# A change to a kernel

A Trainium2 kernel in Tile for eight cores. Each change is traced through the code before it is run; then its result is given, and at the end why.

## The inputs

From the reference program:

~~~python
D_MODEL = 1024
BATCH = 1
SEQ = 1024
DEPTH = 1
CHUNK = 64
Q_BLOCK = 128
HEAD_DIM_RWKV = 64
RWKV_DIM = D_MODEL // 2
RWKV_HEADS = RWKV_DIM // HEAD_DIM_RWKV
DECAY_LORA = 64
ICLR_LORA = 64
GATE_LORA = 160
GN_EPS = 64e-5
MLA_HEADS = D_MODEL // 128
Q_LORA = 384
KV_LORA = 256
QK_NOPE = 64
QK_ROPE = 32
V_HEAD = 64
QK_HEAD = QK_NOPE + QK_ROPE
ROPE_THETA = 10000.0
D_FF = 2752
LN_EPS = 1e-5
RMS_EPS = 1e-6
ALPHA = (2.0 * DEPTH) ** 0.25
BETA = (8.0 * DEPTH) ** -0.25
SHIFT_COLS = 3 * RWKV_DIM + DECAY_LORA + ICLR_LORA + GATE_LORA
MLA_COLS = Q_LORA + KV_LORA + QK_ROPE
IN_COLS = SHIFT_COLS + MLA_COLS + 2 * D_MODEL
kernel_name = "hybrid_rwkv7_mla_macaron_deepnorm"
_first_inputs = setup_float32
~~~

The reference program's inputs, by name, type and shape, before any split over the cores:

~~~text
x: bfloat16 [1, 1024, 1024]
ffn1_w1: bfloat16 [1, 1024, 2752]
ffn1_w3: bfloat16 [1, 1024, 2752]
ffn1_w2: bfloat16 [1, 2752, 1024]
ln1_g: bfloat16 [1, 1024]
ln1_b: bfloat16 [1, 1024]
w_in: bfloat16 [1, 1024, 4544]
mu_shift: bfloat16 [1, 1824]
w0: bfloat16 [1, 512]
w_decay_up: bfloat16 [1, 64, 512]
a0: bfloat16 [1, 512]
w_iclr_up: bfloat16 [1, 64, 512]
w_gate_up: bfloat16 [1, 160, 512]
k_k: bfloat16 [1, 512]
k_a: bfloat16 [1, 512]
r_k: bfloat16 [1, 8, 64]
gn_g: bfloat16 [1, 512]
gn_b: bfloat16 [1, 512]
q_norm_g: bfloat16 [1, 384]
w_q_up: bfloat16 [1, 384, 768]
kv_norm_g: bfloat16 [1, 256]
w_kv_up: bfloat16 [1, 256, 1024]
w_up_rwkv: bfloat16 [1, 512, 1024]
w_up_mla: bfloat16 [1, 512, 1024]
w_o: bfloat16 [1, 1024, 1024]
ln2_g: bfloat16 [1, 1024]
ln2_b: bfloat16 [1, 1024]
ffn2_w1: bfloat16 [1, 1024, 2752]
ffn2_w3: bfloat16 [1, 1024, 2752]
ffn2_w2: bfloat16 [1, 2752, 1024]
ln3_g: bfloat16 [1, 1024]
ln3_b: bfloat16 [1, 1024]
~~~

## The kernel

This version passes the check below. Parts that the changes do not touch are left out, as marked.

~~~python
import numpy as np
import ml_dtypes
import concourse.bass as bass
from concourse import mybir
from concourse.replica_groups import get_hbm_peer
from concourse.libnrt import PhysicalAddress, logical_to_physical_core_id, get_dma_mask_from_physical
BF = mybir.dt.bfloat16
F32 = mybir.dt.float32
AF = mybir.ActivationFunctionType
OP = mybir.AluOpType
AX = mybir.AxisListType
POOL = mybir.EngineType.Pool
G8 = [list(range(8))]
D = 1024
FF = 2752
FH = FF // 2
ALPHA = 2.0 ** 0.25
SHIFT = 1824
MLA0 = 1824
# ... lines 20 to 26 stand in the diff
        "ffn1_w1": (None, None, "hbm"),
# ... lines 28 to 30 left out
def _consts():
# ... lines 32 to 36 left out
    def put(name, a):
        a = np.asarray(a, np.float32)
        cols[name] = (sum(p.shape[1] for p in parts), a.shape[1])
        parts.append(a)
    put("bones", (i // 64 == j // 64))
    put("cen", np.eye(n) - (i // 64 == j // 64) / 64.0)
    su, iu = (i < j), (i <= j)
    put("maskcb", np.concatenate([su, iu], 1))
# ... lines 45 to 51 stand in the diff
    mr = np.zeros((n, 64))
    mr[0, :] = -1e30
    put("amaskr", mr)
# ... lines 55 to 65 left out
def kernel(tc, ins, outs):
    nc = tc.nc
    V, S, T, P = nc.vector, nc.scalar, nc.tensor, nc.gpsimd
# ... lines 69 to 74 left out
    I = {k: (ins[k][0] if ins[k].shape[0] == 1 else ins[k]) for k in ins}
    with (
# ... lines 77 to 83 stand in the diff
        def load(t, o, src, nk, ncol):
            v = t[:, o:o + nk * ncol].rearrange("p (k f) -> p k f", k=nk)
            nc.sync.dma_start(out=v, in_=src)
            return v
# ... lines 88 to 94 stand in the diff
        xp = sb.tile([128, D], BF, name="xp", tag="q1")
        ident_t = sb.tile([128, 128], BF, name="ident_t")
        nc.sync.dma_start(out=xo[:], in_=I["x"][bass.ds(par_ * 128, 128), :])
        S.dma_start(out=ident_t[:], in_=id_d[:, :])
        nc.sync.dma_start(out=xp[:], in_=I["x"][bass.ds(128 - par_ * 128, 128), :])
        ident = ident_t[:]
# ... lines 101 to 112 left out
        def C(name):
            a, w = ccol[name]
            return cst[:, a:a + w]
# ... lines 116 to 121 left out
        prm_rows = {}
        for n in ("k_k", "k_a", "r_k", "gn_g", "gn_b", "q_norm_g", "kv_norm_g"):
            src = I[n]
            if n == "r_k":
                src = src.rearrange("h n -> (h n)")
            rows = src.shape[0] // 128
# ... lines 128 to 134 stand in the diff
        nc.sync.dma_start(out=ctab[:], in_=core_d[bass.ds(pid, 1), :, :].rearrange("o p f -> (o p) f"))
# ... lines 136 to 142 left out
        lnp = {}
        def load_ln(n):
            for s in ("g", "b"):
                t = sb.tile([128, D], BF, name="lnp_" + s)
                nc.sync.dma_start(out=t[:], in_=I["%s_%s" % (n, s)].partition_broadcast(128))
                lnp[n + s] = t
        load_ln("ln1")
        win = I["w_in"].rearrange("(k p) f -> p k f", p=128)
        wA = chunk(win[:, :, MLA0:MLA0 + 512], 8, 512)
        s2 = slot()
        wB = load(s2, 0, win[:, :, MLA0 + 512:MLA0 + 672], 8, 160)
        wqu = load(s2, 1280, I["w_q_up"].rearrange("(k p) f -> p k f", p=128), 3, 768)
# ... lines 155 to 166 left out
        wkvu = load(s3, 0, I["w_kv_up"].rearrange("(k p) f -> p k f", p=128), 2, D)
# ... lines 168 to 170 left out
        def rsqrt(out, in_, w, eps):
            t = wk.tile([128, 8], F32, name="rs_t")
            V.tensor_scalar(t[:, 0:w], in_, 1.0, eps, OP.mult, OP.add)
            P.tensor_tensor(out, t[:, 0:w], nh1[:].to_broadcast([128, w]), OP.pow)
        epsg = sb.tile([128, 1], F32, name="epsg")
        P.memset(epsg[:], 64e-5)
        c8l2 = sb.tile([128, 1], F32, name="c8l2")
# ... lines 178 to 202 stand in the diff
        hT = sb.tile([128, 11, 256], BF, name="ffn1_hT", tag="t7")
        j0 = 0
        for a, b, nco in f1:
            for c0 in range(0, nco, 256):
                nw = min(256, nco - c0)
                pa, pb = psum(), psum()
                for w, pt in ((a, pa), (b, pb)):
                    for j in range((nw + 127) // 128):
                        m = min(128, nw - j * 128)
                        for k in range(8):
# ... lines 213 to 237 stand in the diff
                cc.remote_dma(prx[:], pbf[:], remote_sem=cc.sems[0], pid=peer.peer_pid,
                              routing_id=peer.peer_routing_id, dma_engine_mask=peer.peer_dma_mask)
            cc.wait_inc(cc.sems[0], 16, acquire=[prx[:]])
        prm = sb.tile([128, 64], F32, name="prm")
# ... lines 242 to 247 left out
        omu = sb.tile([128, 15], F32, name="omu")
# ... lines 249 to 252 left out
        V.tensor_scalar(der[:, 4:8], prm[:, ka0:ka0 + 4], -0.5, 1.0, OP.mult, OP.add)
        rmask = sb.tile([128, 4, 128], BF, name="rmask")
        P.memset(rmask[:], 1.0)
# ... lines 256 to 283 stand in the diff
        halo = sb.tile([128, 8], BF, name="halo")
        V.tensor_copy(halo[:], hT1[:, :, 128])
        halos = sb.tile([128, 8, 8], BF, name="halos")
        with tc.collective(replica_groups=G8, shared_outs=[halos[:]], sems=1, stream="halo") as cc:
            (recv,) = cc.sems
            cc.remote_dma_broadcast_einops(halos[:], halo[:], remote_sem=recv, repeat="R p f -> S p R f")
            cc.wait_inc(recv, 16, acquire=[halos[:]])
        hsel = sb.tile([128, 8, 8], F32, name="hsel")
        V.tensor_tensor(hsel[:], halos[:], ctab[:, 32:40].unsqueeze(2).to_broadcast([128, 8, 8]), OP.mult)
# ... lines 293 to 320 stand in the diff
        def shift(dst, src, m, mrow):
            t = wk.tile([128, 128], F32, name="sh_t", bufs=4)
# ... lines 323 to 344 stand in the diff
        V.tensor_tensor(kkr[:], kf[:], bc("k_k"), OP.mult)
        S.activation(flat(ksq), flat(kkr), AF.Square)
        lo = sb.tile([128, 3, 128], F32, name="lo")
        pc = psum()
# ... lines 349 to 354 stand in the diff
        V.tensor_scalar(flat(rn), pn[:], 1e-24, None, OP.max)
        S.activation(flat(rn), flat(rn), AF.Ln, scale=65536.0)
        S.activation(flat(rn), flat(rn), AF.Exp, scale=-0.5, bias=c8l2[:])
# ... lines 358 to 382 left out
        V.tensor_tensor_scan(flat(Lc), flat(rmask), flat(lw), 0.0, OP.mult, OP.add)
        eL = sb.tile([128, 4, 129], F32, name="eL")
        P.memset(eL[:, :, 0:1], 1.0)
# ... lines 386 to 393 stand in the diff
        V.tensor_tensor(flat(fk), flat(fk), flat(kf), OP.mult)
        CR = sb.tile([128, 4, 2, 2, 128], BF, name="CR")
        P.memset(CR[0:64, :, 1], 0.0)
# ... lines 397 to 400 left out
        for par in range(2):
            ps_ = slice(par * 64, par * 64 + 64)
            V.tensor_tensor(CR[ps_, :, par, 0, :], kk[ps_], eL[ps_, :, 0:128], OP.mult)
# ... lines 404 to 410 stand in the diff
            for j in range(4):
                p = psum()
# ... lines 413 to 425 stand in the diff
        for g in range(2):
            level(0, g)
# ... lines 428 to 434 stand in the diff
                T.transpose(p[:, i * 128:(i + 1) * 128], Dt[g][:, i, :], ident)
            S.copy(flat(Dm[g]), p[:, 0:512])
        tok = {}
        def token_major(n, src):
            ptt = psum(BF, 1024)
            for j in range(4):
                T.transpose(ptt[:, j * 128:(j + 1) * 128], src[:, j, :], ident)
            t = sb.tile([128, 512], BF, name="tok_" + n)
# ... lines 443 to 449 stand in the diff
                h = 4 * g + i
                j, par = h // 2, h % 2
                T.matmul(p[:, i * 128:i * 128 + 64], lhsT=CR[:, j, par, 0, :], rhs=ident[:, par * 64:par * 64 + 64],
# ... lines 453 to 455 left out
            S.activation(X[:, 4 * g:4 * g + 4].rearrange("p h f -> p (h f)"), p[:], AF.Copy, scale=-1.0)
# ... lines 457 to 469 stand in the diff
                T.matmul(pt[:], lhsT=ident, rhs=flat(Dt[g]), start=True, stop=False)
                for i in range(4):
                    T.matmul(pt[:, i * 128:(i + 1) * 128], lhsT=Z[g][:, i, :], rhs=Dt[g][:, i, :], start=False, stop=(i == 3))
                if l < 5:
                    nm = wk.tile([128, 4, 128], BF, name="Dm%d" % g)
                    pd = psum()
                    T.matmul(pd[:], lhsT=ident, rhs=flat(Dm[g]), start=True, stop=False)
# ... lines 477 to 485 stand in the diff
        W = sb.tile([128, 8, 128], BF, name="W")
# ... lines 487 to 493 stand in the diff
        for g in range(2):
# ... lines 495 to 501 stand in the diff
            for i in range(4):
# ... lines 503 to 505 left out
            (S.copy if g == 0 else V.tensor_copy)(W[:, 4 * g:4 * g + 4].rearrange("p h f -> p (h f)"), pw2[:])
        bT, kT, dP = ft("bT", BF), ft("kT", BF), ft("dP", BF)
# ... lines 508 to 515 stand in the diff
        P.memset(msg[:], 0.0)
# ... lines 517 to 528 left out
        for par in range(2):
# ... lines 530 to 616 stand in the diff
            mx = wk.tile([128, 8], F32, name="mx", bufs=4)
# ... lines 618 to 624 stand in the diff
                    T.matmul(ps_s[:, w - 64:w], lhsT=C("amaskl")[0:96, :], rhs=C("amaskr")[0:96, :], start=False,
# ... lines 626 to 629 left out
                pss.append((ps_s, c0, w))
            if len(pss) == 2:
# ... lines 632 to 654 stand in the diff
            cc.wait_inc(recv, 16, acquire=[orc[:]])
        pg = psum()
        for j in range(4):
# ... lines 658 to 664 stand in the diff
        rk2 = ft("rk2", BF)
# ... lines 666 to 672 stand in the diff
        P.tensor_tensor(gT[:], gT[:], bc("gn_g"), OP.mult)
        RB = ft("RB", BF)
# ... lines 675 to 679 left out
        pRv = pR[:].rearrange("p (j t) -> p j t", j=4)
# ... lines 681 to 708 stand in the diff
                    T.matmul(p[:, i * 128:(i + 1) * 128], lhsT=wum[:, k, d:d + 128], rhs=oT[:, k, :],
# ... lines 710 to 731 left out
        S.activation(flat(yr), flat(yr), AF.Exp, scale=-0.5)
# ... lines 733 to 736 left out
        for g in range(2):
            p = psum()
            for i in range(4):
                d = (4 * g + i) * 128
                for k in range(4):
# ... lines 742 to 751 stand in the diff
                         start=(k == 0), stop=(k == 7))
        u2 = sb.tile([128, D], F32, name="u")
        for c in range(2):
# ... lines 755 to 771 stand in the diff
# ... lines 772 to 784 left out
        for c in range(6):
            a, b, nco = f2[c]
            pa, pb = psum(), psum()
            for w, pt in ((a, pa), (b, pb)):
                for j in range((nco + 127) // 128):
                    m = min(128, nco - j * 128)
# ... lines 791 to 803 stand in the diff
                T.matmul(po[h][:], lhsT=hT[0:m, j, :], rhs=w2c[j // 4][0:m, j % 4, h * 512:(h + 1) * 512],
                         start=(j == 0), stop=(j == 21))
        u3 = sb.tile([128, D], F32, name="u")
# ... lines 807 to 820 stand in the diff
# ... lines 821 to 823 left out
                cc.remote_dma(evv[rank // 4][:, rank % 4, :], ot[:], remote_sem=cc.sems[0], pid=pa0.pnc,
                              routing_id=pa0.rid, dma_engine_mask=get_dma_mask_from_physical(arm.pa.phys, p0))
                if rank == 0:
                    tot = sum(get_dma_mask_from_physical(logical_to_physical_core_id(base + r, node), p0).bit_count()
                              for r in range(8))
                    cc.wait_inc(cc.sems[0], tot, acquire=evv)
        sent = V.memset(ot[:, 0:1], 0.0)
        ov = outs[0][0].rearrange("(r p) f -> p r f", p=128)
        for q in range(2):
            st = nc.sync.dma_start(out=ov[:, 4 * q:4 * q + 4, :], in_=evv[q])
            tc.add_manual_dep(st.ins, sent.ins.name, mybir.DependencyInfo(mybir.DependencyClass.Sync, mybir.DependencyReason.DATA),
                              reason="store after the send")
~~~

## The check

Each version is built for the chip and then run in the instruction-level simulator with its race detector on. The run must end, and the outputs must be finite and agree with the reference within bounds. A version can fail by a data race, a semaphore race, a deadlock, NaN or inf, wrong values, a read of memory that it has not written, or a refusal by the build. The simulator fills memory that was never written with NaN and refuses most reads of bytes that still belong to an earlier tile. Tile gives a tile its slot at its first write; tiles of one tag take their slots in the order in which the code first writes them, while other ready work may be reordered; a deadlock over slots is found when the kernel is built.

## Change 1, to the kernel above

~~~diff
--- before.py
+++ after.py
@@ -20,7 +20,7 @@
 GATE0 = 2496
 EM05 = float(np.exp(-0.5))
 SCALE = 96.0 ** -0.5
-WBUFS = 5
+WBUFS = 9
 def input_shard_spec():
     return {
         "x": (None, ("core_a", "core_b"), None),
@@ -45,7 +45,7 @@
     for l in range(7):
         b = 1 << l
         m = (i // (2 * b) == j // (2 * b)) & ((i // b) % 2 == 0) & ((j // b) % 2 == 1)
-        put("lv%d" % l, -1.0 * m)
+        put("lv%d" % l, -1.0 * (m if l in (0, 6) else m.T))
     ml = np.zeros((n, n))
     ml[0, :64] = 1.0
     put("amaskl", ml)
@@ -77,7 +77,7 @@
         tc.sbuf_pool(name="sb", bufs=1) as sb,
         tc.sbuf_pool(name="wp", bufs=WBUFS) as wp,
         tc.sbuf_pool(name="wk", bufs=2) as wk,
-        tc.psum_pool(name="ps", bufs=8) as pp,
+        tc.psum_pool(name="ps", bufs=4) as pp,
     ):
         def slot():
             return wp.tile([128, 4096], BF, name="wchunk", tag="w")
@@ -88,7 +88,9 @@
         def chunk(src, nk, ncol):
             return load(slot(), 0, src, nk, ncol)
         def psum(dt=F32, n=512):
-            return pp.tile([128, n], dt, name="psA", tag="a", bufs=8)
+            return pp.tile([128, n], dt, name="psA", tag="a", bufs=4)
+        def psm(dt=F32, n=512):
+            return pp.tile([128, n], dt, name="psM", tag="m", bufs=4)
         def flat(t):
             return t[:].rearrange("p j t -> p (j t)")
         xo = sb.tile([128, D], BF, name="xo", tag="q0")
@@ -128,7 +130,7 @@
             nc.sync.dma_start(out=prow[r0:r0 + rows, :], in_=src.rearrange("(r f) -> r f", f=128))
             prm_rows[n] = (r0, rows)
             r0 += rows
-        brow = sb.tile([1, 2, 512], BF, name="brow")
+        brow = sb.tile([1, 2, 512], BF, name="brow", tag="r2")
         nc.sync.dma_start(out=brow[:, 0, :], in_=I["w0"].rearrange("(r f) -> r f", r=1))
         nc.sync.dma_start(out=brow[:, 1, :], in_=I["a0"].rearrange("(r f) -> r f", r=1))
         ctab = sb.tile([128, 40], F32, name="ctab")
@@ -178,25 +180,28 @@
         P.memset(c8l2[:], 8.0 * float(np.log(2.0)))
         nh1 = sb.tile([128, 1], F32, name="nh1")
         P.memset(nh1[:], -0.5)
-        def ln_stats(u, eps):
+        def layer_norm(u, n, eps, out, tail=None):
             st = wk.tile([128, 2, 6], F32, name="ln_st")
             for c in range(2):
                 V.bn_stats(st[:, c, :], u[:, c * 512:(c + 1) * 512])
             ag = wk.tile([128, 2], F32, name="ln_ag")
             V.bn_aggr(ag[:], st[:].rearrange("p a b -> p (a b)"))
-            rs = wk.tile([128, 2], F32, name="ln_rs")
-            rsqrt(rs[:, 0:1], ag[:, 1:2], 1, eps)
-            V.scalar_tensor_tensor(rs[:, 1:2], ag[:, 0:1], -1.0, rs[:, 0:1], OP.mult, OP.mult)
-            return rs
-        def ln_apply(u, rs, n, out, c):
-            sl = slice(c * 256, (c + 1) * 256)
-            E = P if c == 3 else V
-            S.activation(u[:, sl], u[:, sl], AF.Identity, bias=rs[:, 1:2], scale=rs[:, 0:1])
-            E.tensor_tensor(u[:, sl], u[:, sl], lnp[n + "g"][:, sl], OP.mult)
-            E.tensor_tensor(out[:, sl], u[:, sl], lnp[n + "b"][:, sl], OP.add)
+            rs = wk.tile([128, 1], F32, name="ln_rs")
+            rsqrt(rs[:], ag[:, 1:2], 1, eps)
+            sls = [slice(c * 256, (c + 1) * 256) for c in range(4)]
+            for c in (0, 3, 1, 2):
+                V.scalar_tensor_tensor(u[:, sls[c]], u[:, sls[c]], ag[:, 0:1], lnp[n + "g"][:, sls[c]], OP.subtract, OP.mult)
+            for c in (0, 3, 1, 2):
+                if c == 3:
+                    S.activation(u[:, sls[c]], u[:, sls[c]], AF.Identity, scale=rs[:])
+                    P.tensor_tensor(out[:, sls[c]], u[:, sls[c]], lnp[n + "b"][:, sls[c]], OP.add)
+                else:
+                    V.scalar_tensor_tensor(out[:, sls[c]], u[:, sls[c]], rs[:], lnp[n + "b"][:, sls[c]], OP.mult, OP.add)
+                if tail:
+                    tail(c, sls[c])
         xT = sb.tile([128, 8, 256], BF, name="xT", tag="t4")
         for i, src in enumerate((xo, xp)):
-            pt = psum(BF, 1024)
+            pt = psm(BF, 1024)
             for k in range(8):
                 T.transpose(pt[:, k * 128:(k + 1) * 128], src[:, k * 128:(k + 1) * 128], ident)
             (V.tensor_copy if i == 0 else S.copy)(xT[:, :, i * 128:(i + 1) * 128], pt[:].rearrange("p (k t) -> p k t", k=8))
@@ -213,25 +218,25 @@
                             T.matmul(pt[0:m, j * 256:(j + 1) * 256], lhsT=w[:, k, c0 + j * 128:c0 + j * 128 + m],
                                      rhs=xT[:, k, :], start=(k == 0), stop=(k == 7))
                 m, n = min(128, nw), (nw + 127) // 128
-                si = wk.tile([128, 512], F32, name="ffn_si", tag="si", bufs=2)
+                si = wk.tile([128, 512], F32, name="ffn_si", tag="si", bufs=3)
                 S.activation(si[0:m, 0:n * 256], pa[0:m, 0:n * 256], AF.Silu)
                 V.tensor_tensor(hT[0:m, j0:j0 + n, :].rearrange("p j t -> p (j t)"), si[0:m, 0:n * 256],
                                 pb[0:m, 0:n * 256], OP.mult)
                 j0 += n
-        def ffn1_out(t0):
-            po = [psum(), psum()]
+        def ffn1_out(t0, last=True):
+            po = [psm(), psm()]
             for j in range(11):
                 m = 96 if j == 10 else 128
                 for h in range(2):
                     T.matmul(po[h][:], lhsT=hT[0:m, j, t0:t0 + 128], rhs=w2c[j // 4][0:m, j % 4, h * 512:(h + 1) * 512],
-                             start=(j == 0), stop=(j == 10))
+                             start=(j == 0), stop=(last and j == 10))
             return po
         pq = ffn1_out(128)
         pbf = sb.tile([128, D], BF, name="pbf", tag="q2")
         S.copy(pbf[:, 0:512], pq[0][:])
         V.tensor_copy(pbf[:, 512:1024], pq[1][:])
         prx = sb.tile([128, D], BF, name="prx", tag="q3")
-        po = ffn1_out(0)
+        po = ffn1_out(0, last=False)
         with tc.collective(replica_groups=G8, shared_outs=[prx[:]], sems=1, stream="pair") as cc:
             for arm in tc.SwitchCoreId([POOL], n=128):
                 peer = get_hbm_peer(arm.pa)
@@ -256,28 +261,30 @@
         P.memset(rmask[:, :, 0:1], 0.0)
         for q in range(1, 4):
             P.memset(wgu[q * 32:q * 32 + 32, 1, :], 0.0)
+        for h in range(2):
+            T.matmul(po[h][:], lhsT=ident, rhs=prx[:, h * 512:(h + 1) * 512], start=False, stop=True)
         u = sb.tile([128, D], F32, name="u")
         for c in range(2):
             sl = slice(c * 512, (c + 1) * 512)
-            V.scalar_tensor_tensor(u[:, sl], prx[:, sl], 0.5 / ALPHA, xo[:, sl], OP.mult, OP.add)
-        for c in range(2):
-            sl = slice(c * 512, (c + 1) * 512)
-            V.scalar_tensor_tensor(u[:, sl], po[c][:], 0.5 / ALPHA, u[:, sl], OP.mult, OP.add)
+            V.scalar_tensor_tensor(u[:, sl], po[c][:], 0.5 / ALPHA, xo[:, sl], OP.mult, OP.add)
         h1 = sb.tile([128, D], F32, name="h1")
         h1b = sb.tile([128, D], BF, name="h1b")
         h1l = sb.tile([128, D], BF, name="h1l", tag="m0")
         hT1 = sb.tile([128, 8, 129], BF, name="hT1")
         lT1 = sb.tile([128, 8, 128], BF, name="lT1", tag="m1")
-        rs = ln_stats(u, 1e-5 / ALPHA ** 2)
-        pth, ptl = psum(BF, 1024), psum(BF, 1024)
-        for c in (3, 0, 1, 2):
+        def tail(c, sl):
+            S.copy(h1b[:, sl], h1[:, sl])
+        layer_norm(u, "ln1", 1e-5 / ALPHA ** 2, h1, tail)
+        for c in (0, 3, 1, 2):
             sl = slice(c * 256, (c + 1) * 256)
-            ln_apply(u, rs, "ln1", h1, c)
-            S.copy(h1b[:, sl], h1[:, sl])
             (P if c == 3 else V).tensor_tensor(h1l[:, sl], h1[:, sl], h1b[:, sl], OP.subtract)
-        for c in range(8):
-            T.transpose(pth[:, c * 128:(c + 1) * 128], h1b[:, c * 128:(c + 1) * 128], ident)
-        V.tensor_copy(hT1[:, :, 1:129], pth[:].rearrange("p (k t) -> p k t", k=8))
+        pth = [psm(BF, 512), psm(BF, 512)]
+        ptl = psum(BF, 1024)
+        for c in (0, 1, 6, 7, 2, 3, 4, 5):
+            o = (c % 4) * 128
+            T.transpose(pth[c // 4][:, o:o + 128], h1b[:, c * 128:(c + 1) * 128], ident)
+        V.tensor_copy(hT1[:, 0:4, 1:129], pth[0][:].rearrange("p (k t) -> p k t", k=4))
+        S.copy(hT1[:, 4:8, 1:129], pth[1][:].rearrange("p (k t) -> p k t", k=4))
         for c in range(8):
             T.transpose(ptl[:, c * 128:(c + 1) * 128], h1l[:, c * 128:(c + 1) * 128], ident)
         S.copy(flat(lT1), ptl[:])
@@ -293,28 +300,17 @@
         hs1 = sb.tile([128, 8], F32, name="hs1")
         V.tensor_reduce(hs1[:], hsel[:].rearrange("p r k -> p k r"), AX.X, OP.add)
         V.tensor_copy(hT1[:, :, 0], hs1[:])
-        latf = sb.tile([128, 5, 128], BF, name="lath")
-        latl = sb.tile([128, 5, 128], BF, name="latl")
-        lsq = sb.tile([128, 5, 128], BF, name="lsq")
-        pl = [psum() for _ in range(5)]
-        for s, src in enumerate((hT1[:, :, 1:129], lT1[:])):
+        latf = sb.tile([128, 5, 128], BF, name="lath", tag="g0")
+        latl = sb.tile([128, 5, 128], BF, name="latl", tag="g1")
+        lsq = sb.tile([128, 5, 128], BF, name="lsq", tag="g2")
+        pl = [psm() for _ in range(4)] + [psum()]
+        def lat_pass(s, src):
             for j in range(5):
                 w, c = (wA, j * 128) if j < 4 else (wB, 0)
                 for k in range(8):
                     T.matmul(pl[j][:, 0:128], lhsT=w[:, k, c:c + 128], rhs=src[:, k, :],
                              start=(s == 0 and k == 0), stop=(s == 1 and k == 7))
-        pk = psum()
-        for s, src in enumerate((hT1[:, :, 1:129], lT1[:])):
-            for k in range(8):
-                T.matmul(pk[:, 0:32], lhsT=src[:, k, :], rhs=wB[:, k, 128:160],
-                         start=(s == 0 and k == 0), stop=(s == 1 and k == 7))
-        ng0 = prm_rows["q_norm_g"][0]
-        for j in range(5):
-            sl = pl[j][:, 0:128]
-            g = prm[:, ng0 + j:ng0 + j + 1]
-            S.activation(latf[:, j, :], sl, AF.Identity, scale=g)
-            V.scalar_tensor_tensor(latl[:, j, :], sl, g, latf[:, j, :], OP.mult, OP.subtract)
-            S.activation(lsq[:, j, :], sl, AF.Square)
+        lat_pass(0, hT1[:, :, 1:129])
         def proj(w, c0, m, dst):
             for k in range(8):
                 T.matmul(dst, lhsT=w[:, k, c0:c0 + m], rhs=hT1[:, k, :], start=(k == 0), stop=(k == 7))
@@ -323,22 +319,31 @@
             S.activation(t[0:m, :], src[:, 1:129], AF.Identity, scale=omu[0:m, mrow:mrow + 1])
             V.scalar_tensor_tensor(dst, src[:, 0:128], prm[0:m, mrow:mrow + 1], t[0:m, :], OP.mult, OP.add)
         def ft(name, dt=F32):
-            if name in ("gT", "bg", "RB"):
+            if name in ("gT", "bg", "RB", "eN"):
                 return sb.tile([128, 4, 128], dt, name=name)
             if dt is BF:
-                return sb.tile([128, 4, 128], dt, name="b_" + name, tag="b1", bufs=12)
-            return sb.tile([128, 4, 128], dt, name="f_" + name, tag="f2", bufs=7)
+                return sb.tile([128, 4, 128], dt, name="b_" + name, tag="b1", bufs=10)
+            return sb.tile([128, 4, 128], dt, name="f_" + name, tag="f2", bufs=5)
         def bc(name):
             r, n = prm_rows[name]
             return prm[:, r:r + n].unsqueeze(2).to_broadcast([128, n, 128])
-        def proj4(n, row):
+        def proj4(n, row, slow=False):
             t = ft("p_" + n, BF)
+            if slow:
+                t1, t2 = ft("t1"), ft("t2")
             for jj in range(2):
                 pr = psum()
                 for j in range(2):
                     proj(wrkv[n], (2 * jj + j) * 128, 128, pr[:, j * 129:(j + 1) * 129])
                 for j in range(2):
-                    shift(t[:, 2 * jj + j, :], pr[:, j * 129:(j + 1) * 129], 128, row + 2 * jj + j)
+                    i, src = 2 * jj + j, pr[:, j * 129:(j + 1) * 129]
+                    if slow:
+                        S.activation(t1[:, i, :], src[:, 1:129], AF.Identity, scale=omu[:, row + i:row + i + 1])
+                        S.activation(t2[:, i, :], src[:, 0:128], AF.Identity, scale=prm[:, row + i:row + i + 1])
+                    else:
+                        shift(t[:, i, :], src, 128, row + i)
+            if slow:
+                P.tensor_tensor(flat(t), flat(t1), flat(t2), OP.add)
             return t
         kf = proj4("k", 4)
         kkr, ksq = ft("kkr"), ft("ksq", BF)
@@ -349,6 +354,12 @@
         proj(wC, 0, 128, pc[:, 0:129])
         proj(wC, 128, 128, pc[:, 129:258])
         proj(wC, 256, 32, pc[0:32, 258:387])
+        lat_pass(1, lT1[:])
+        pk = psum()
+        for s, src in enumerate((hT1[:, :, 1:129], lT1[:])):
+            for k in range(8):
+                T.matmul(pk[:, 0:32], lhsT=src[:, k, :], rhs=wB[:, k, 128:160],
+                         start=(s == 0 and k == 0), stop=(s == 1 and k == 7))
         pn = psum()
         T.matmul(pn[:], lhsT=C("bones"), rhs=flat(ksq), start=True, stop=True)
         rn = ft("rn")
@@ -386,8 +397,8 @@
         S.activation(eL[:, :, 1:129], Lc[:], AF.Exp, scale=-0.5 * EM05)
         eN = ft("eN")
         S.activation(eN[:], Lc[:], AF.Exp, scale=0.5 * EM05)
-        rf = proj4("r", 0)
-        vf = proj4("v", 8)
+        rf = proj4("r", 0, True)
+        vf = proj4("v", 8, True)
         fk = ft("fk", BF)
         for j in range(4):
             S.activation(fk[:, j, :], ta[:, j, :], AF.Identity, scale=der[:, j:j + 1], bias=der[:, 4 + j:5 + j])
@@ -404,7 +415,7 @@
             P.tensor_tensor(CR[ps_, :, par, 1, :], rf[ps_], eL[ps_, :, 1:129], OP.mult)
         V.scalar_tensor_tensor(flat(bh), flat(ab), 0.5, flat(eN), OP.mult, OP.mult)
         V.tensor_tensor(flat(kh), flat(fk), flat(eN), OP.mult)
-        AT = sb.tile([128, 8, 2, 128], BF, name="AT")
+        AT = sb.tile([128, 8, 2, 128], BF, name="AT", tag="u")
         AK = sb.tile([128, 8, 2, 128], BF, name="AK", tag="t4")
         mk = C("maskcb").unsqueeze(1).to_broadcast([128, 2, 256])
         for dst, lh in ((AT, bh), (AK, kh)):
@@ -413,13 +424,92 @@
                 for par in range(2):
                     T.matmul(p[:, par * 256:(par + 1) * 256], lhsT=lh[:, j, :],
                              rhs=CR[:, j, par].rearrange("p c t -> p (c t)"), start=True, stop=True)
-                V.tensor_tensor(dst[:, 2 * j:2 * j + 2].rearrange("p h c t -> p h (c t)"),
-                                p[:].rearrange("p (h c) -> p h c", h=2), mk, OP.mult)
+                dv = dst[:, 2 * j:2 * j + 2].rearrange("p h c t -> p h (c t)")
+                if dst is AT:
+                    V.tensor_tensor(dv, p[:].rearrange("p (h c) -> p h c", h=2), mk, OP.mult)
+                else:
+                    S.copy(dv, p[:].rearrange("p (h c) -> p h c", h=2))
+                    P.tensor_tensor(dv, dv, mk, OP.mult)
+        ng0 = prm_rows["q_norm_g"][0]
+        for j in range(5):
+            sl = pl[j][:, 0:128]
+            g = prm[:, ng0 + j:ng0 + j + 1]
+            S.activation(latf[:, j, :], sl, AF.Identity, scale=g)
+            V.scalar_tensor_tensor(latl[:, j, :], sl, g, latf[:, j, :], OP.mult, OP.subtract)
+            S.activation(lsq[:, j, :], sl, AF.Square)
+        for j in range(3):
+            T.matmul(pk[:, 64:65], lhsT=lsq[:, j, :], rhs=C("ones")[:, 0:1], start=(j == 0), stop=(j == 2))
+        for j in range(2):
+            T.matmul(pk[:, 65:66], lhsT=lsq[:, 3 + j, :], rhs=C("ones")[:, 0:1], start=(j == 0), stop=(j == 1))
+        rms = sb.tile([128, 2], F32, name="rms")
+        rst = sb.tile([128, 2], F32, name="rst")
+        V.tensor_scalar(rms[:, 0:1], pk[:, 64:65], 1.0 / 384, 1e-6, OP.mult, OP.add)
+        V.tensor_scalar(rms[:, 1:2], pk[:, 65:66], 1.0 / 256, 1e-6, OP.mult, OP.add)
+        P.tensor_tensor(rst[:], rms[:], nh1[:].to_broadcast([128, 2]), OP.pow)
+        snd = sb.tile([128, 8, 448], BF, name="snd", tag="t7")
+        qpe = sb.tile([128, 9, 32], F32, name="qpe", tag="g3")
+        V.tensor_copy(qpe[:, 8, :], pk[:, 0:32])
+        for g in range(2):
+            hs = slice(4 * g, 4 * g + 4)
+            pqh = psm()
+            for s, src in enumerate((latf, latl)):
+                for j in range(3):
+                    T.matmul(pqh[:, 0:384], lhsT=src[:, j, :], rhs=wqu[:, j, 384 * g:384 * g + 384],
+                             start=(s == 0 and j == 0), stop=(s == 1 and j == 2))
+            pqv = pqh[:, 0:384].rearrange("p (h f) -> p h f", h=4)
+            S.activation(snd[:, hs, 0:64], pqv[:, :, 0:64], AF.Identity, scale=rst[:, 0:1])
+            V.scalar_tensor_tensor(snd[:, hs, 96:160], pqv[:, :, 0:64], rst[:, 0:1], snd[:, hs, 0:64], OP.mult, OP.subtract)
+            S.activation(qpe[:, hs, :], pqv[:, :, 64:96], AF.Identity, scale=rst[:, 0:1])
+        rt = sb.tile([128, 4, 9, 16], F32, name="rt", tag="r3")
+        cosb = ctab[:, 0:16].unsqueeze(1).to_broadcast([128, 9, 16])
+        sinb = ctab[:, 16:32].unsqueeze(1).to_broadcast([128, 9, 16])
+        x1, x2 = qpe[:, :, 0:16], qpe[:, :, 16:32]
+        P.tensor_tensor(rt[:, 0], x1, cosb, OP.mult)
+        P.tensor_tensor(rt[:, 1], x2, sinb, OP.mult)
+        V.tensor_tensor(rt[:, 2], x2, cosb, OP.mult)
+        V.tensor_tensor(rt[:, 3], x1, sinb, OP.mult)
+        rp = sb.tile([128, 9, 32], F32, name="rp")
+        P.tensor_tensor(rp[:, :, 0:16], rt[:, 0], rt[:, 1], OP.subtract)
+        V.tensor_tensor(rp[:, :, 16:32], rt[:, 2], rt[:, 3], OP.add)
+        V.tensor_copy(snd[:, :, 64:96], rp[:, 0:8, :])
+        V.tensor_tensor(snd[:, :, 160:192], rp[:, 0:8, :], snd[:, :, 64:96], OP.subtract)
+        kp = rp[:, 8:9, :].to_broadcast([128, 8, 32])
+        P.tensor_copy(snd[:, :, 256:288], kp)
+        P.tensor_tensor(snd[:, :, 352:384], kp, snd[:, :, 256:288], OP.subtract)
+        for g in range(2):
+            hs = slice(4 * g, 4 * g + 4)
+            pkv = psm()
+            for s, src in enumerate((latf, latl)):
+                for j in range(2):
+                    T.matmul(pkv[:], lhsT=src[:, 3 + j, :], rhs=wkvu[:, j, g * 512:(g + 1) * 512],
+                             start=(s == 0 and j == 0), stop=(s == 1 and j == 1))
+            pkvv = pkv[:].rearrange("p (h f) -> p h f", h=4)
+            S.activation(snd[:, hs, 192:256], pkvv[:, :, 0:64], AF.Identity, scale=rst[:, 1:2])
+            V.scalar_tensor_tensor(snd[:, hs, 288:352], pkvv[:, :, 0:64], rst[:, 1:2], snd[:, hs, 192:256], OP.mult, OP.subtract)
+            S.activation(snd[:, hs, 384:448], pkvv[:, :, 64:128], AF.Identity, scale=rst[:, 1:2])
+        rcv = sb.tile([128, 8, 448], BF, name="rcv")
+        with tc.collective(replica_groups=G8, shared_outs=[rcv[:]], sems=1, stream="qkv") as cc:
+            (recv,) = cc.sems
+            cc.remote_dma_broadcast_einops(rcv[:], snd[:], remote_sem=recv, rearrange="R p S f -> S p R f")
+            cc.wait_inc(recv, 16, acquire=[rcv[:]])
+        tg = sb.tile([128, 16, 128], BF, name="tg")
+        for q in range(4):
+            wG = chunk(win[:, :, GATE0 + 512 * q:GATE0 + 512 * (q + 1)], 8, 512)
+            p = psm()
+            for j in range(4):
+                for k in range(8):
+                    T.matmul(p[:, j * 128:(j + 1) * 128], lhsT=wG[:, k, j * 128:(j + 1) * 128], rhs=hT1[:, k, 1:129],
+                             start=(k == 0), stop=(k == 7))
+            S.activation(tg[:, 4 * q:4 * q + 4, :].rearrange("p j t -> p (j t)"), p[:], AF.Tanh, scale=0.5)
+        wum = chunk(I["w_up_mla"].rearrange("(k p) f -> p k f", p=128), 4, D)
+        wur = chunk(I["w_up_rwkv"].rearrange("(k p) f -> p k f", p=128), 4, D)
+        wo = [chunk(I["w_o"][c * 512:(c + 1) * 512, :].rearrange("(k p) f -> p k f", p=128), 4, D) for c in range(2)]
+        load_ln("ln2")
         lv = {}
         def level(l, g):
-            t = sb.tile([128, 4, 128], BF, name="lv%d_%d" % (l, g), tag="lv%d" % g, bufs=4)
+            t = sb.tile([128, 4, 128], BF, name="lv%d_%d" % (l, g), tag="lv%d" % g, bufs=2)
             mm = C("lv%d" % l).unsqueeze(1).to_broadcast([128, 4, 128])
-            (V if l < 2 else P).tensor_tensor(t[:], AT[:, 4 * g:4 * g + 4, 0, :], mm, OP.mult)
+            (V if l < 1 else P).tensor_tensor(t[:], AT[:, 4 * g:4 * g + 4, 0, :], mm, OP.mult)
             lv[l, g] = t
         Dm, Dt = [None, None], [None, None]
         idb = ident.unsqueeze(1).to_broadcast([128, 4, 128])
@@ -428,7 +518,6 @@
             Dt[g] = wk.tile([128, 4, 128], BF, name="Dt%d" % g)
             V.tensor_tensor(Dt[g][:], lv[0, g][:], idb, OP.add)
         for g in range(2):
-            level(1, g)
             Dm[g] = wk.tile([128, 4, 128], BF, name="Dm%d" % g)
             p = psum(BF, 1024)
             for i in range(4):
@@ -443,7 +532,7 @@
             S.copy(t[:], ptt[:, 0:512])
             tok[n] = t
         token_major("v", vf)
-        X = sb.tile([128, 8, 128], BF, name="X")
+        X = sb.tile([128, 8, 128], BF, name="X", tag="r2")
         def rhs(g):
             p = psum()
             for i in range(4):
@@ -457,13 +546,15 @@
         for l in range(1, 6):
             Z = [None, None]
             for g in range(2):
-                if l < 6:
-                    level(l + 1, g)
+                if l == 2:
+                    level(6, g)
                 pz = psum()
                 for i in range(4):
-                    T.matmul(pz[:, i * 128:(i + 1) * 128], lhsT=lv[l, g][:, i, :], rhs=Dm[g][:, i, :], start=True, stop=True)
-                Z[g] = wk.tile([128, 4, 128], BF, name="Z%d" % g)
-                (S.copy if g == 0 else V.tensor_copy)(flat(Z[g]), pz[:])
+                    T.matmul(pz[:, i * 128:(i + 1) * 128], lhsT=AT[:, 4 * g + i, 0, :], rhs=Dm[g][:, i, :],
+                             start=True, stop=True)
+                Z[g] = wk.tile([128, 4, 128], BF, name="Z%d" % g, bufs=1)
+                V.tensor_tensor(Z[g][:], pz[:].rearrange("p (h t) -> p h t", h=4),
+                                C("lv%d" % l).unsqueeze(1).to_broadcast([128, 4, 128]), OP.mult)
             for g in range(2):
                 nt = wk.tile([128, 4, 128], BF, name="Dt%d" % g)
                 pt = psum()
@@ -477,9 +568,9 @@
                     for i in range(4):
                         T.matmul(pd[:, i * 128:(i + 1) * 128], lhsT=Dt[g][:, i, :], rhs=Z[g][:, i, :], start=False,
                                  stop=(i == 3))
-                    V.tensor_copy(flat(nm), pd[:])
+                    S.copy(flat(nm), pd[:])
                     Dm[g] = nm
-                S.copy(flat(nt), pt[:])
+                (S.copy if g == 0 else V.tensor_copy)(flat(nt), pt[:])
                 Dt[g] = nt
             if l in (2, 3):
                 rhs(l - 2)
@@ -487,7 +578,7 @@
         xs, ys = [None, None], [None, None]
         for g in range(2):
             px = psum()
-            xs[g] = wk.tile([128, 4, 128], BF, name="Z%d" % g)
+            xs[g] = wk.tile([128, 4, 128], BF, name="Z%d" % g, bufs=1)
             for i in range(4):
                 T.matmul(px[:, i * 128:(i + 1) * 128], lhsT=Dt[g][:, i, :], rhs=X[:, 4 * g + i, :], start=True, stop=True)
             (S.copy if g == 0 else V.tensor_copy)(flat(xs[g]), px[:])
@@ -495,7 +586,7 @@
             py = psum()
             for i in range(4):
                 T.matmul(py[:, i * 128:(i + 1) * 128], lhsT=lv[6, g][:, i, :], rhs=xs[g][:, i, :], start=True, stop=True)
-            ys[g] = wk.tile([128, 4, 128], BF, name="Z%d" % g)
+            ys[g] = wk.tile([128, 4, 128], BF, name="Z%d" % g, bufs=1)
             (S.copy if g == 0 else V.tensor_copy)(flat(ys[g]), py[:])
         for g in range(2):
             pw2 = psum()
@@ -508,8 +599,7 @@
         elb = eL[:, :, 128:129].to_broadcast([128, 4, 128])
         P.tensor_tensor(bT[:], bh[:], elb, OP.mult)
         P.tensor_tensor(kT[:], kh[:], elb, OP.mult)
-        for j in range(4):
-            V.tensor_scalar(dP[:, j, :], ident, eL[:, j, 128:129], None, OP.mult)
+        P.tensor_tensor(dP[:], idb, elb, OP.mult)
         token_major("b", bT)
         token_major("k", kT)
         msg = sb.tile([128, 8, 192], BF, name="msg")
@@ -530,87 +620,32 @@
             ps_ = slice(par * 64, par * 64 + 64)
             V.tensor_copy(msgv[ps_, :, par, par * 64:par * 64 + 64], pmv[ps_, :, 0:64])
             S.copy(msgv[ps_, :, par, 128:192], pmv[ps_, :, 64:128])
-        mrc = sb.tile([128, 8, 192], BF, name="mrc")
+        mrc = sb.tile([128, 8, 192], BF, name="mrc", tag="r3")
         with tc.collective(replica_groups=G8, shared_outs=[mrc[:]], sems=1, stream="chunk") as cc:
             (recv,) = cc.sems
             cc.remote_dma_broadcast_einops(mrc[:], msg[:], remote_sem=recv, rearrange="R p S f -> S p R f")
             cc.wait_inc(recv, 16, acquire=[mrc[:]])
-        SS = sb.tile([128, 8, 64], BF, name="SS")
+        SS = sb.tile([128, 8, 64], BF, name="SS", tag="g2")
         P.memset(SS[:, 0, :], 0.0)
         for c in range(7):
             pS = psum()
             T.matmul(pS[:, 0:64], lhsT=ident, rhs=mrc[:, c, 128:192], start=True, stop=False)
             T.matmul(pS[:, 0:64], lhsT=mrc[:, c, 0:128], rhs=SS[:, c, :], start=False, stop=True)
             V.tensor_copy(SS[:, c + 1, :], pS[:, 0:64])
-        src_ = sb.tile([128, 8, 64], BF, name="Src")
+        src_ = sb.tile([128, 8, 64], BF, name="Src", tag="g3")
         with tc.collective(replica_groups=G8, shared_outs=[src_[:]], sems=1, stream="state") as cc:
             (recv,) = cc.sems
             cc.remote_dma_broadcast_einops(src_[:], SS[:], remote_sem=recv, rearrange="R p S f -> S p R f")
             cc.wait_inc(recv, 16, acquire=[src_[:]])
-        for j in range(3):
-            T.matmul(pk[:, 64:65], lhsT=lsq[:, j, :], rhs=C("ones")[:, 0:1], start=(j == 0), stop=(j == 2))
-        for j in range(2):
-            T.matmul(pk[:, 65:66], lhsT=lsq[:, 3 + j, :], rhs=C("ones")[:, 0:1], start=(j == 0), stop=(j == 1))
-        rms = sb.tile([128, 2], F32, name="rms")
-        rst = sb.tile([128, 2], F32, name="rst")
-        V.tensor_scalar(rms[:, 0:1], pk[:, 64:65], 1.0 / 384, 1e-6, OP.mult, OP.add)
-        V.tensor_scalar(rms[:, 1:2], pk[:, 65:66], 1.0 / 256, 1e-6, OP.mult, OP.add)
-        P.tensor_tensor(rst[:], rms[:], nh1[:].to_broadcast([128, 2]), OP.pow)
-        snd = sb.tile([128, 8, 448], BF, name="snd", tag="t7")
-        qpe = sb.tile([128, 9, 32], F32, name="qpe")
-        V.tensor_copy(qpe[:, 8, :], pk[:, 0:32])
-        for g in range(2):
-            hs = slice(4 * g, 4 * g + 4)
-            pqh = psum()
-            for s, src in enumerate((latf, latl)):
-                for j in range(3):
-                    T.matmul(pqh[:, 0:384], lhsT=src[:, j, :], rhs=wqu[:, j, 384 * g:384 * g + 384],
-                             start=(s == 0 and j == 0), stop=(s == 1 and j == 2))
-            pqv = pqh[:, 0:384].rearrange("p (h f) -> p h f", h=4)
-            S.activation(snd[:, hs, 0:64], pqv[:, :, 0:64], AF.Identity, scale=rst[:, 0:1])
-            V.scalar_tensor_tensor(snd[:, hs, 96:160], pqv[:, :, 0:64], rst[:, 0:1], snd[:, hs, 0:64], OP.mult, OP.subtract)
-            S.activation(qpe[:, hs, :], pqv[:, :, 64:96], AF.Identity, scale=rst[:, 0:1])
-        rt = sb.tile([128, 4, 9, 16], F32, name="rt")
-        cosb = ctab[:, 0:16].unsqueeze(1).to_broadcast([128, 9, 16])
-        sinb = ctab[:, 16:32].unsqueeze(1).to_broadcast([128, 9, 16])
-        x1, x2 = qpe[:, :, 0:16], qpe[:, :, 16:32]
-        P.tensor_tensor(rt[:, 0], x1, cosb, OP.mult)
-        P.tensor_tensor(rt[:, 1], x2, sinb, OP.mult)
-        V.tensor_tensor(rt[:, 2], x2, cosb, OP.mult)
-        V.tensor_tensor(rt[:, 3], x1, sinb, OP.mult)
-        rp = sb.tile([128, 9, 32], F32, name="rp")
-        P.tensor_tensor(rp[:, :, 0:16], rt[:, 0], rt[:, 1], OP.subtract)
-        V.tensor_tensor(rp[:, :, 16:32], rt[:, 2], rt[:, 3], OP.add)
-        V.tensor_copy(snd[:, :, 64:96], rp[:, 0:8, :])
-        V.tensor_tensor(snd[:, :, 160:192], rp[:, 0:8, :], snd[:, :, 64:96], OP.subtract)
-        kp = rp[:, 8:9, :].to_broadcast([128, 8, 32])
-        P.tensor_copy(snd[:, :, 256:288], kp)
-        P.tensor_tensor(snd[:, :, 352:384], kp, snd[:, :, 256:288], OP.subtract)
-        for g in range(2):
-            hs = slice(4 * g, 4 * g + 4)
-            pkv = psum()
-            for s, src in enumerate((latf, latl)):
-                for j in range(2):
-                    T.matmul(pkv[:], lhsT=src[:, 3 + j, :], rhs=wkvu[:, j, g * 512:(g + 1) * 512],
-                             start=(s == 0 and j == 0), stop=(s == 1 and j == 1))
-            pkvv = pkv[:].rearrange("p (h f) -> p h f", h=4)
-            S.activation(snd[:, hs, 192:256], pkvv[:, :, 0:64], AF.Identity, scale=rst[:, 1:2])
-            V.scalar_tensor_tensor(snd[:, hs, 288:352], pkvv[:, :, 0:64], rst[:, 1:2], snd[:, hs, 192:256], OP.mult, OP.subtract)
-            S.activation(snd[:, hs, 384:448], pkvv[:, :, 64:128], AF.Identity, scale=rst[:, 1:2])
-        rcv = sb.tile([128, 8, 448], BF, name="rcv")
-        with tc.collective(replica_groups=G8, shared_outs=[rcv[:]], sems=1, stream="qkv") as cc:
-            (recv,) = cc.sems
-            cc.remote_dma_broadcast_einops(rcv[:], snd[:], remote_sem=recv, rearrange="R p S f -> S p R f")
-            cc.wait_inc(recv, 16, acquire=[rcv[:]])
         qk = {}
         for n, o, tg_ in (("qh", 0, "q0"), ("kh", 192, "q1"), ("ql", 96, "q2"), ("kl", 288, "q3")):
             t = sb.tile([96, 8, 128], BF, name="T_" + n, tag=tg_)
-            p = psum(BF, 1024)
+            p = psm(BF, 1024)
             for i in range(8):
                 T.transpose(p[0:96, i * 128:(i + 1) * 128], rcv[:, i, o:o + 96], ident)
             (S.copy if n[0] == "q" else V.tensor_copy)(flat(t), p[0:96, :])
             qk[n] = flat(t)
-        osd = sb.tile([128, 8, 64], BF, name="osd")
+        osd = sb.tile([128, 8, 64], BF, name="osd", tag="g0")
         for i in range(7, -1, -1):
             nk = 128 * (i + 1)
             qs = slice(i * 128, i * 128 + 128)
@@ -618,7 +653,7 @@
             pss = []
             for b, c0 in enumerate(range(0, nk, 512)):
                 c1 = min(nk, c0 + 512)
-                ps_s = psum()
+                ps_s = psm()
                 w = c1 - c0
                 T.matmul(ps_s[:, 0:w], lhsT=qk["qh"][:, qs], rhs=qk["kh"][:, c0:c1], start=True, stop=False)
                 if c1 == nk:
@@ -632,23 +667,23 @@
                 V.tensor_scalar(mx[:, 2:3], mx[:, 0:1], mx[:, 1:2], -SCALE, OP.max, OP.mult)
             else:
                 V.tensor_scalar(mx[:, 2:3], mx[:, 0:1], -SCALE, None, OP.mult)
-            pr_ = wk.tile([128, 1024], BF, name="prob")
+            pr_ = wk.tile([128, 1024], BF, name="prob", tag="si", bufs=3)
             for b, (ps_s, c0, w) in enumerate(pss):
                 S.activation(pr_[:, c0:c0 + w], ps_s[:, 0:w], AF.Exp, bias=mx[:, 2:3], scale=SCALE,
                              accum_out=mx[:, 3 + b:4 + b])
             if len(pss) == 2:
                 V.tensor_tensor(mx[:, 3:4], mx[:, 3:4], mx[:, 4:5], OP.add)
             V.reciprocal(mx[:, 5:6], mx[:, 3:4])
-            ptp = psum(BF, 1024)
+            ptp = psm(BF, 1024)
             for c in range(i + 1):
                 T.transpose(ptp[:, c * 128:(c + 1) * 128], pr_[:, c * 128:(c + 1) * 128], ident)
             pT = wk.tile([128, 8, 128], BF, name="probT")
             (V.tensor_copy if i % 2 else S.copy)(pT[:, 0:i + 1, :].rearrange("p a b -> p (a b)"), ptp[:, 0:nk])
-            po_ = psum()
+            po_ = psm()
             for c in range(i + 1):
                 T.matmul(po_[:, 0:64], lhsT=pT[:, c, :], rhs=rcv[:, c, 384:448], start=(c == 0), stop=(c == i))
             V.tensor_scalar(osd[:, i, :], po_[:, 0:64], mx[:, 5:6], None, OP.mult)
-        orc = sb.tile([128, 8, 64], BF, name="orc")
+        orc = sb.tile([128, 8, 64], BF, name="orc", tag="g1")
         with tc.collective(replica_groups=G8, shared_outs=[orc[:]], sems=1, stream="att") as cc:
             (recv,) = cc.sems
             cc.remote_dma_broadcast_einops(orc[:], osd[:], remote_sem=recv, rearrange="R p S f -> S p R f")
@@ -658,7 +693,7 @@
             js = slice(j * 128, (j + 1) * 128)
             T.matmul(pg[:, js], lhsT=wgu[:, 0, js], rhs=lob[:, 1, :], start=True, stop=False)
             T.matmul(pg[:, js], lhsT=wgu[:, 1, js], rhs=lob[:, 2, :], start=False, stop=True)
-        gT = ft("gT")
+        gT = ft("gT", BF)
         S.copy(flat(gT), pg[:])
         rk = ft("rk", BF)
         P.tensor_tensor(flat(rk), flat(rf), flat(fk), OP.mult)
@@ -666,7 +701,7 @@
         P.tensor_tensor(rk2[:], rk[:], bc("r_k"), OP.mult)
         pb_ = psum()
         T.matmul(pb_[:], lhsT=C("bones"), rhs=flat(rk2), start=True, stop=True)
-        bg = ft("bg")
+        bg = ft("bg", BF)
         V.tensor_tensor(flat(bg), pb_[:], flat(vf), OP.mult)
         P.tensor_tensor(bg[:], bg[:], bc("gn_b"), OP.add)
         P.tensor_tensor(flat(bg), flat(bg), flat(gT), OP.mult)
@@ -681,28 +716,15 @@
         for par in range(2):
             ps_ = slice(par * 64, par * 64 + 64)
             V.tensor_tensor(RB[ps_], pRv[ps_], CR[ps_, :, par, 1, :], OP.add)
-        tg = sb.tile([128, 16, 128], BF, name="tg")
-        for q in range(4):
-            wG = chunk(win[:, :, GATE0 + 512 * q:GATE0 + 512 * (q + 1)], 8, 512)
-            p = psum()
-            for j in range(4):
-                for k in range(8):
-                    T.matmul(p[:, j * 128:(j + 1) * 128], lhsT=wG[:, k, j * 128:(j + 1) * 128], rhs=hT1[:, k, 1:129],
-                             start=(k == 0), stop=(k == 7))
-            S.activation(tg[:, 4 * q:4 * q + 4, :].rearrange("p j t -> p (j t)"), p[:], AF.Tanh, scale=0.5)
-        wum = chunk(I["w_up_mla"].rearrange("(k p) f -> p k f", p=128), 4, D)
-        wur = chunk(I["w_up_rwkv"].rearrange("(k p) f -> p k f", p=128), 4, D)
-        wo = [chunk(I["w_o"][c * 512:(c + 1) * 512, :].rearrange("(k p) f -> p k f", p=128), 4, D) for c in range(2)]
-        load_ln("ln2")
         oT = ft("oT", BF)
-        p = psum(BF, 1024)
+        p = psm(BF, 1024)
         orf = orc[:].rearrange("p h f -> p (h f)")
         for j in range(4):
             T.transpose(p[:, j * 128:(j + 1) * 128], orf[:, j * 128:(j + 1) * 128], ident)
         S.copy(flat(oT), p[:, 0:512])
         mix = sb.tile([128, 8, 128], BF, name="mix", tag="m0")
         for g in range(2):
-            p = psum()
+            p = psm()
             for i in range(4):
                 d = (4 * g + i) * 128
                 for k in range(4):
@@ -742,10 +764,10 @@
                     T.matmul(p[:, i * 128:(i + 1) * 128], lhsT=wur[:, k, d:d + 128], rhs=yz[:, k, :],
                              start=(k == 0), stop=(k == 3))
             sl = slice(g * 512, (g + 1) * 512)
-            t = wk.tile([128, 512], F32, name="mixt", tag="si", bufs=2)
+            t = wk.tile([128, 512], F32, name="mixt", tag="si", bufs=3)
             V.scalar_tensor_tensor(t[:], tg[:, 4 * g:4 * g + 4, :].rearrange("p j t -> p (j t)"), 1.0, p[:], OP.add, OP.mult)
             V.tensor_tensor(flat(mxb)[:, sl], t[:], flat(mix)[:, sl], OP.add)
-        po = [psum(), psum()]
+        po = [psm(), psm()]
         for k in range(8):
             for h in range(2):
                 T.matmul(po[h][:], lhsT=mxb[:, k, :], rhs=wo[k // 4][:, k % 4, h * 512:(h + 1) * 512],
@@ -755,17 +777,17 @@
             sl = slice(c * 512, (c + 1) * 512)
             V.scalar_tensor_tensor(u2[:, sl], po[c][:], 0.5 / ALPHA, h1[:, sl], OP.mult, OP.add)
         h2 = sb.tile([128, D], F32, name="h1")
-        rs = ln_stats(u2, 1e-5 / ALPHA ** 2)
         h2b = sb.tile([128, D], BF, name="h1b")
-        for c in (3, 0, 1, 2):
-            sl = slice(c * 256, (c + 1) * 256)
-            ln_apply(u2, rs, "ln2", h2, c)
+        def tail2(c, sl):
             S.copy(h2b[:, sl], h2[:, sl])
+        layer_norm(u2, "ln2", 1e-5 / ALPHA ** 2, h2, tail2)
         hT2 = sb.tile([128, 8, 128], BF, name="hT2", tag="m0")
-        pt = psum(BF, 1024)
-        for c in range(8):
-            T.transpose(pt[:, c * 128:(c + 1) * 128], h2b[:, c * 128:(c + 1) * 128], ident)
-        V.tensor_copy(flat(hT2), pt[:])
+        pth = [psum(BF, 512), psum(BF, 512)]
+        for c in (0, 1, 6, 7, 2, 3, 4, 5):
+            o = (c % 4) * 128
+            T.transpose(pth[c // 4][:, o:o + 128], h2b[:, c * 128:(c + 1) * 128], ident)
+        V.tensor_copy(hT2[:, 0:4, :].rearrange("p k t -> p (k t)"), pth[0][:])
+        S.copy(hT2[:, 4:8, :].rearrange("p k t -> p (k t)"), pth[1][:])
         w1 = I["ffn2_w1"].rearrange("(k p) f -> p k f", p=128)
         w3 = I["ffn2_w3"].rearrange("(k p) f -> p k f", p=128)
         f2 = []
@@ -791,13 +813,13 @@
                     for k in range(8):
                         T.matmul(pt[0:m, j * 128:(j + 1) * 128], lhsT=w[:, k, j * 128:j * 128 + m],
                                  rhs=hT2[:, k, :], start=(k == 0), stop=(k == 7))
-            si = wk.tile([128, 512], F32, name="ffn_si", tag="si", bufs=2)
+            si = wk.tile([128, 512], F32, name="ffn_si", tag="si", bufs=3)
             for m, j0, j1 in ([(128, 0, 4)] if nco == 512 else [(128, 0, 1), (64, 1, 2)]):
                 sl = slice(j0 * 128, j1 * 128)
                 S.activation(si[0:m, sl], pa[0:m, sl], AF.Silu)
                 V.tensor_tensor(hT[0:m, c * 4 + j0:c * 4 + j1, :].rearrange("p j t -> p (j t)"),
                                 si[0:m, sl], pb[0:m, sl], OP.mult)
-        po = [psum(), psum()]
+        po = [psm(), psm()]
         for j in range(22):
             m = 64 if j == 21 else 128
             for h in range(2):
@@ -807,14 +829,10 @@
         for c in range(2):
             sl = slice(c * 512, (c + 1) * 512)
             V.scalar_tensor_tensor(u3[:, sl], po[c][:], 0.5 / ALPHA, h2[:, sl], OP.mult, OP.add)
-        rs = ln_stats(u3, 1e-5 / ALPHA ** 2)
         ot = sb.tile([128, D], BF, name="h1b")
-        for c in (3, 0, 1, 2):
-            ln_apply(u3, rs, "ln3", ot, c)
+        layer_norm(u3, "ln3", 1e-5 / ALPHA ** 2, ot)
         ev = [slot(), slot()]
         evv = [t[:].rearrange("p (r f) -> p r f", r=4) for t in ev]
-        for t in ev:
-            P.memset(t[:], 0.0)
         with tc.collective(replica_groups=G8, shared_outs=evv, sems=1, stream="out") as cc:
             for arm in tc.SwitchCoreId([POOL], n=512):
                 rank = arm.logical % 8
~~~

### Trace

1. The hunks in order.
- Constants and pools: `WBUFS` goes 5 to 9. Masks lv1 to lv5 are transposed. PSUM splits into tags "a" and "m", 4 slots each.
- `brow` takes tag r2. `layer_norm` replaces `ln_stats`/`ln_apply`. "si" gets 3 buffers.
- FFN1: `po` stays open and `prx` is added by matmul. `pth` becomes two tiles.
- Latents: `lat_pass` is split in two, and `latf`, `latl`, `lsq` take g0 to g2.
- `ft` shrinks b1 to 10 and f2 to 5. `proj4` gains a slow form. AT takes tag "u". AK is masked on Pool.
- The q/k/v send, gate work and late weight loads move before the solver.
- Solver: lv and Z buffers shrink, and the mask follows the matmul. `dP` moves to Pool.
- mrc, SS, src_, osd and orc share tags. `prob` joins "si". gT and bg become BF16.
- The second norm and transposes are rewritten. At the output, `P.memset(t[:], 0.0)` over `ev` is deleted.

2. PSUM count. Four plus four banks make eight. At FFN1 `pq` and `po` hold all four "m" slots. `pth` waits for the copies of `pq`, which precede it, and for the `u` operations that read `po`. `pl` then takes four "m" slots and one "a" slot, and `pk` another "a" slot. Two "a" slots remain for pc, pn, pw, pa_, pr and p, each read out in turn. The next psm tile, `pqh`, follows the reads of `pl`. Attention at i=7 holds two score tiles, `ptp` and `po_`: four. No cycle appears.

3. Does the open group in `po` lose its sum? Each half has its own bank, and the first matmul has start=True at j=0. The last adds `ident` times `prx` with start=False, stop=True. Nothing else starts a group in those banks. In `pl[j]`, pass 0 starts and pass 1 stops, with pc in another bank. In `pk`, columns 0:32 finish before columns 64 and 65 start. The Trainium skill's PSUM page says a first matmul clears written-bits, not data, so the finished columns remain.

4. Layer norm. The first pass forms (u − mean)·g and the second multiplies by rs and adds b, which is the same formula. Chunk 3 scales on ScalarE and adds on GpSimd, all in SBUF. `tail` reads each slice after it is written.

5. Is masking after the matmul equal to masking before? At level l, `Dm` is block diagonal with blocks of b=2^l. In AT^T·Dm, the entry (a,c) sums only k in c's block, so the mask at (a,k) equals the mask at (a,c). The factor must be m.T on the output, and `m if l in (0, 6) else m.T` supplies it for l=1..5. Levels 0 and 6 still mask AT directly and keep m. For l=1 (b=2), l=3 (b=8) and l=5 (b=32) the identity holds.

6. lv with two buffers: level 0 takes one slot per g and level 6 a second at l=2. That fits. Z with one buffer: Z at l=1 is read by the pt and pd matmuls before Z at l=2 is written. `xs` is read for `py`, then `ys` takes the slot. Whether `pw2` also reads `xs` lies in lines 503 to 505, which are left out, so no finding rests on it.

7. Shared tags. AT is 8·2·128·2 = 4096 bytes, as is `u`, and `u` is dead after the first norm. r2: `brow` and X are 2048 bytes each. g0: latf is read before osd. g1: latl before orc. g2: lsq before SS. g3: qpe before src_. r3: rt before mrc. Each earlier reader precedes the new writer. The b1 and f2 counts depend on lines 358 to 382, which are left out. The SBUF total cannot be formed: w adds 4·8192 = 32 KiB and the sharing returns much of it.

8. Moved reads. `rcv` is acquired before the transposes. `tg` reads hT1 columns 1:129, already written. The four wG slots are read by the gate matmuls, so nine slots can also hold wum, wur and two wo chunks. `AK` is copied from PSUM by ScalarE, and GpSimd then masks it in SBUF, so no GpSimd operand is in PSUM.

9. The deleted memset. `ev = [slot(), slot()]` takes two "w" slots, by now used by earlier weight chunks. Who writes those bytes? The remote send targets `evv[rank // 4][:, rank % 4, :]`: rank 0 fills evv[0] row 0, rank 3 row 3, rank 7 evv[1] row 3. The wait stands under `if rank == 0:` with `tot` counted for eight senders and `acquire=evv`. So the gathering core is rank 0.

10. Do ranks 1 to 7 read `evv`? The stores `nc.sync.dma_start(out=ov[:, 4 * q:4 * q + 4, :], in_=evv[q])` stand outside the switch and the `if`, for q=0 and q=1, on every core. If the send goes to rank 0, as the lone wait implies, rank 5 stores two 8 KiB-per-partition tiles that nobody wrote on rank 5. Formerly the Pool memset made them zeros there. Now they hold an earlier weight chunk. Could `shared_outs=evv` count as a write? It declares the destination, but on rank 5 no data arrives and no acquire runs. Lines 821 to 823 hold the start of the arm and could only choose the peer; they are left out.

11. On rank 0 all eight rows arrive and the wait covers both tiles, so that core stays right. For the remaining cores no printed line closes the read.

12. Forecast. The arithmetic, PSUM slots and moved sections close. The one opening found is the store of `evv` on ranks 1 to 7, whose only local writer was the deleted memset. A refused read of bytes of an earlier "w" tile is expected there. Doubt remains over whether the collective's declaration hands over those bytes on every core.

Verdict before the run: it reads memory that it has not written, or goes out of bounds (chance of passing: 42 in 100).

### Result

The version read memory that it had not written, or went out of bounds.

~~~text
concourse.bass_interp.WorkerFailure: Worker process crashed during simulation: 7 (exit code 1), 8 (exit code 1)
Worker 7 raised RuntimeError: Attempt to read data for sbuf tensor wchunk_2718 (id: 254) accessed memory that's potentially conflicting with
- wchunk_2242 (line 83, id: 230)
(The other workers' errors are in this exception's `raised`, and on stderr.)
~~~

## Trying a fix

Step 10 found it. The refused tile `wchunk_2718` (id 254) is, most likely, one of the two `ev` slots read by the final stores; `wchunk_2242` (id 230) is the earlier weight chunk whose bytes remain. A local write must claim both tiles on every core.

~~~diff
--- before.py
+++ after.py
@@ -834,4 +834,6 @@
         ev = [slot(), slot()]
         evv = [t[:].rearrange("p (r f) -> p r f", r=4) for t in ev]
+        for t in ev:
+            P.memset(t[:], 0.0)
         with tc.collective(replica_groups=G8, shared_outs=evv, sems=1, stream="out") as cc:
             for arm in tc.SwitchCoreId([POOL], n=512):
~~~

The two memsets write every byte of both `ev` tiles before the collective, so the stores find owned and written data on every core, as in the passing kernel. No tile or slot is added. The store comes at the very end, so most reads before it have likely passed already. What remains open is the comparison of values, with `gT` and `bg` now in BF16, and any race that the stopped run hid. Chance of passing: 86 in 100.

The patched version passed the check.

The run confirms the missing local write: with the memsets back the check passes, though the patched version was not run on a chip. It cures the fault, since the other cores store zeros again. It gives up one part of the change, the deleted memset, and on the gathering core the arrivals again follow a fill that they overwrite. "A local write must claim both tiles on every core" is stronger than the runs show: the fault found lies on cores that store without receiving, and keeping the stores to the receiving core might also do.

## Why change 1 failed

The rule that decides the case is that most reads of bytes that still belong to an earlier tile are refused, this store's read of `evv` among them; it comes from the check's own description and from the message. Here `cc.wait_inc` announces a count for later accesses to wait on, and writes no bytes on any core. Before the change the memset protected the stores: cores that receive nothing read zeros.

On a chip the unrepaired stores would put stale weight bytes into the output of cores other than rank 0. Whether anyone uses those outputs is not printed, so the harm is unclear.

The trace in hindsight. The forecast was right, by the right cause: steps 9 and 10 decided it, and they hold. The result settles step 10's doubt: `shared_outs=evv` did not hand the bytes over on every core. Step 6 left `pw2` and step 7 left the b1 and f2 counts to omitted lines; the pass of the patched version shows no fault in either. That rank 0 is the destination was inferred from the lone wait, with the peer's selection left out.

To carry over. When a change deletes a memset of a tile that a remote send fills, list every core that later reads the tile and check that each one either receives the send, with an acquire for it, or has another writer.
